# A change to a kernel

A Trainium2 kernel in raw Bass. Each change is traced through the code before it is run; then its result is given, and at the end why.

## The inputs

From the reference program:

~~~python
D_MODEL = 1024
BATCH = 1
SEQ = 1024
DEPTH = 1
DEC_BATCH = 1
DEC_SEQ = 32
PAST_LEN = 512
CHUNK = 64
N_HEADS = 16
N_KV_HEADS = 4
HEAD_DIM = 64
GROUP = N_HEADS // N_KV_HEADS
ROT_DIM = HEAD_DIM // 4
ROPE_THETA = 500000.0
WINDOW = 128
WIN_CHUNKS = WINDOW // CHUNK
ATTN_SCALE = HEAD_DIM ** -0.5
LRU_WIDTH = D_MODEL
LRU_BLOCKS = 16
LRU_BLOCK_DIM = LRU_WIDTH // LRU_BLOCKS
LRU_C = 8.0
CONV_W = 4
D_FF = -(-8 * D_MODEL // (3 * 256)) * 256
Q_W = N_HEADS * HEAD_DIM
KV_W = N_KV_HEADS * HEAD_DIM
N_IN = Q_W + 2 * KV_W + 2 * LRU_WIDTH + 2 * D_MODEL
IN_SPLITS = (Q_W, Q_W + KV_W, Q_W + 2 * KV_W, Q_W + 2 * KV_W + LRU_WIDTH, Q_W + 2 * KV_W + 2 * LRU_WIDTH)
RMS_EPS = 1e-6
NEG_INF = -1e30
kernel_name = "hybrid_swa_sink_rglru_streaming_step"
_drawn_inputs = setup_inputs
def setup_inputs(seed: int = 0) -> dict:
    key = jax.random.key(seed)
    ks = jax.random.split(key, 26)
    f32 = jnp.float32
    nrm = lambda k, shape, s: jax.random.normal(k, shape, f32) * s
    u = jax.random.uniform(ks[16], (DEPTH, LRU_WIDTH), f32, minval=0.9, maxval=0.999)
    base = u ** (1.0 / LRU_C)
    lru_lambda = jnp.log(base) - jnp.log1p(-base)
    return {
        "x_prompt": nrm(ks[0], (BATCH, SEQ, D_MODEL), 1.0),
        "x_sample": nrm(ks[1], (DEC_BATCH, DEC_SEQ, D_MODEL), 1.0),
        "cache_k": nrm(ks[2], (DEPTH, DEC_BATCH, WINDOW, N_KV_HEADS, HEAD_DIM), 1.0),
        "cache_v": nrm(ks[3], (DEPTH, DEC_BATCH, WINDOW, N_KV_HEADS, HEAD_DIM), 1.0),
        "state_conv": nrm(ks[4], (DEPTH, DEC_BATCH, CONV_W - 1, LRU_WIDTH), 1.0),
        "state_lru": nrm(ks[5], (DEPTH, DEC_BATCH, LRU_WIDTH), 0.5),
        "attn_norm": 1.0 + nrm(ks[6], (DEPTH, D_MODEL), 0.05),
        "w_in": nrm(ks[7], (DEPTH, D_MODEL, N_IN), D_MODEL ** -0.5),
        "q_norm": 1.0 + nrm(ks[8], (DEPTH, HEAD_DIM), 0.05),
        "k_norm": 1.0 + nrm(ks[9], (DEPTH, HEAD_DIM), 0.05),
        "sinks": nrm(ks[10], (DEPTH, N_HEADS), 0.5),
        "conv_w": nrm(ks[11], (DEPTH, CONV_W, LRU_WIDTH), CONV_W ** -0.5),
        "conv_b": nrm(ks[12], (DEPTH, LRU_WIDTH), 0.01),
        "w_rg": nrm(ks[13], (DEPTH, LRU_BLOCKS, LRU_BLOCK_DIM, LRU_BLOCK_DIM), LRU_BLOCK_DIM ** -0.5),
        "b_rg": nrm(ks[14], (DEPTH, LRU_WIDTH), 0.01),
        "w_ig": nrm(ks[15], (DEPTH, LRU_BLOCKS, LRU_BLOCK_DIM, LRU_BLOCK_DIM), LRU_BLOCK_DIM ** -0.5),
        "b_ig": nrm(ks[17], (DEPTH, LRU_WIDTH), 0.01),
        "lru_lambda": lru_lambda,
        "w_attn_out": nrm(ks[18], (DEPTH, Q_W, D_MODEL), Q_W ** -0.5),
        "w_lru_out": nrm(ks[19], (DEPTH, LRU_WIDTH, D_MODEL), LRU_WIDTH ** -0.5),
        "w_o": nrm(ks[20], (DEPTH, D_MODEL, D_MODEL), D_MODEL ** -0.5),
        "ffn_norm": 1.0 + nrm(ks[21], (DEPTH, D_MODEL), 0.05),
        "w_gate_up": nrm(ks[22], (DEPTH, D_MODEL, 2 * D_FF), D_MODEL ** -0.5),
        "w_down": nrm(ks[23], (DEPTH, D_FF, D_MODEL), D_FF ** -0.5),
    }
def setup_inputs(seed=0):
    import zlib
    import numpy as np
    out = dict(_drawn_inputs(seed))
    spreads = {}
    factors = {'q_norm': 8.0, 'sinks': 64.0, 'b_rg': 23.002, 'b_ig': 8.0}
    for name, (base, spread) in spreads.items():
        noise = np.random.default_rng([zlib.crc32(name.encode()), seed]).standard_normal(out[name].shape)
        drawn = base * np.exp(spread * noise) if base else spread * noise
        out[name] = __import__('jax').numpy.asarray(drawn.astype(out[name].dtype))
    for name, factor in factors.items():
        out[name] = (out[name] * factor).astype(out[name].dtype)
    return out
~~~

## The kernel

This version passes the check below. Parts that the changes do not touch are left out, as marked.

~~~python
import math
from contextlib import ExitStack
import numpy as np
import concourse.bass as bass
from concourse import mybir
D = 1024
SEQ, DEC = 1024, 32
T = SEQ + DEC
PAST = 512
CHUNK, WINDOW, HD, KVH = 64, 128, 64, 4
ROT, THETA = HD // 4, 500000.0
FF = 2816
# ... lines 13 to 27 left out
SIDE_MM = 4 * 3 * KC * NB
START_MM, SLOT_MM, LATE_MM = 66, 11, 6
RING_A = 4
(V_G1, V_G2, V_W0, V_W1, V_W2, V_W3, V_CB, V_BR, V_BI, V_LAM, V_S0, V_S1, V_S2, V_H0, V_SP, V_NSP) = range(16)
NV_IN, NV = 14, 16
C_ID, C_ONE, C_BLK, C_PERM, C_VEC = 0, P, 2 * P, 3 * P, 4 * P
C_GAIN = C_VEC + KC * NV_IN
C_SINK = C_GAIN + 2
C_END = C_SINK + D // P
HT = 32
def unit_shape(u):
    if u == AU - 1:
        return DEC, KV_CACHED + DEC, SEQ
    return CHUNK, min(u + 1, 2) * CHUNK, u * CHUNK
class Count:
    def __init__(self):
        self.at, self.reg = 0, None
    def add(self, n=1):
        self.at += n
    def enter(self, reg, first, per):
        self.entry, self.first, self.per, self.reg = self.at, first, per, reg
        self.at -= per * first
    def leave(self, trips):
        assert self.at == self.entry - self.per * self.first + self.per, "the loop's body advances by `per`"
        self.at, self.reg = self.entry + self.per * trips, None
    def value(self, plus=0):
        return self.at + plus if self.reg is None else self.reg * self.per + (self.at + plus)
class Job:
    def __init__(self, bank, before, after, unit, done):
        self.bank, self.before, self.after, self.unit, self.done = bank, before, after, unit, done
class Plan:
    def __init__(self, job_done, unit_done):
        self.job_done, self.unit_done = job_done, unit_done
        self.uses = [Count() for _ in range(6)]
        self.jobs, self.units, self.bank, self.banks = Count(), Count(), 0, 6
    def ring(self, banks):
        self.bank, self.banks = 0, banks
    def take(self, last=False):
        b = self.bank
        self.bank = (b + 1) % self.banks
        u = self.uses[b]
        if last:
            done = (self.unit_done, self.units.value(1))
        else:
            done = (self.job_done, self.jobs.value(1))
        job = Job(b, u.value(), u.value(1), self.units.value(), done)
        u.add()
        (self.units if last else self.jobs).add()
        return job
def step_mm(i):
    return START_MM + SLOT_MM * i + LATE_MM * (i >= 2)
L_FRONT = 6
FRONT_UNITS = (0, 1, 2, 4, 3, 5)
V_FIRST = 4
JOBS_L = 4 * NB + 4 * NB
KG_DMAS, VG_DMAS = 16 * 4, 16 * 5
PAIR_ROWS = ROT // 2
TURNED = (13, 14, 17, 20, 23)
V_PAIR = 12
A_UNIT, B_UNIT, Q_UNIT = (46, 47, 50, 53, 56, 59, 62, 65), 38, (36, 48, 54, 60)
EARLY = [(8 * _g - 2 if _g else 0) + u for _g in range(GROUPS) for u in FRONT_UNITS] + [30, 31, 34, 35, 36, 37]
SIDE_UNIT = len(EARLY)
for _g in range(GROUPS):
    EARLY += [A_UNIT[2 * _g], B_UNIT + 2 * _g, B_UNIT + 2 * _g + 1, A_UNIT[2 * _g + 1]]
    EARLY += [Q_UNIT[_g + 1], Q_UNIT[_g + 1] + 1] if _g < GROUPS - 1 else []
EARLY_N = len(EARLY)
WLO_UNITS, WAO_UNITS = (12, 20, 28, 32), (51, 57, 63, 66)
WO_UNIT, FF_UNIT = 68, 68 + KC
HALF = T // 2
QB = HALF // 2
KQ = 4
SLOTS = 4
PRODUCTS = 7
F_TILES = FF // P
LRU_OUT, ATTN_OUT, OUT, GATE_UP, DOWN = 0, 1, 2, 3, 4
DOWN_ROWS = (4, 4, 3)
PHASES = DOWN + len(DOWN_ROWS)
PAIRS = (KC // 2, KC // 2, KC // 2, F_TILES) + (KC // 2,) * len(DOWN_ROWS)
PHASE_FIRST = tuple(sum(PAIRS[:t]) for t in range(PHASES + 1))
N_PAIRS = PHASE_FIRST[PHASES]
# ... lines 108 to 114 stand in the diff
HIGHS = ((0, 1, 2, 4, 5, 3, 6), (0, 1, 4, 5, 2, 3, 6), (0, 1, 2, 5, 4, 3, 6), (1, 0, 5, 2, 3, 4, 6)) + ((0, 1, 4, 5, 2, 3, 6),) * 3
MERGED_LRU = 3 * PAIRS[LRU_OUT]
X_LOADED = {ATTN_OUT: 32, DOWN: 64, DOWN + 1: 96, DOWN + 2: 128}
def phase_of(p):
    return max(t for t in range(PHASES) if PHASE_FIRST[t] <= p)
def by_rows(t):
    return t in (LRU_OUT, ATTN_OUT) or t >= DOWN
def chunks_of(t):
    return DOWN_ROWS[t - DOWN] if t >= DOWN else KQ
def products_of(p):
    return len(PLAIN_ORDER) if p == PLAIN else PRODUCTS
def in_fp32(p, r):
    t = phase_of(p)
    return p == PLAIN or p == X_FIRST[t] and r in FP32[t]
SPLIT = [(p, r) for p in range(N_PAIRS) for r in range(products_of(p)) if not in_fp32(p, r)]
SPLIT_AT = {pr: i for i, pr in enumerate(SPLIT)}
ENDED = [sum(2 * products_of(q) for q in range(p)) for p in range(N_PAIRS + 1)]
SPLITS = [sum(q < p for q, _ in SPLIT) for p in range(N_PAIRS + 1)]
def ended(p, r, n=1):
    return ENDED[p] + 2 * r + n + 1
def nth(p):
    return p - (p > PLAIN)
def nth_low(t, k):
    return PRODUCTS * t + LOWS[t].index(k) + 1
def nth_high(t, k):
    return PRODUCTS * t + HIGHS[t].index(k) + 1
def two_loads(t):
    return t in (LRU_OUT, ATTN_OUT, PHASES - 1)
def loads(p):
    return 16 * sum(1 + two_loads(phase_of(q)) for q in range(p % 2, p + 1, 2))
def res_loads(p):
    def bufs(q):
        t = phase_of(q)
        return {LRU_OUT: (q % 2,), ATTN_OUT: (0, 1), OUT: (int(q == PHASE_FIRST[OUT] + 1),), GATE_UP: ()}.get(t, ((q - PHASE_FIRST[DOWN]) % 2,))
    return {b: 16 * sum(b in bufs(q) for q in range(p + 1)) for b in bufs(p)}
def w_high_after():
    at = {(0, 3): SPLIT[:SLOTS]}
    for s in range(SLOTS, len(SPLIT)):
        p, r = SPLIT[s - SLOTS]
        made, k = SPLIT[s]
        first = made - 1
        if first in X_FIRST[1:]:
            if k in (1, 2, 3):
                p, r = first, k + 2
            elif k == 0 and first == X_FIRST[GATE_UP]:
                p, r = first, 0
        at.setdefault((p, r), []).append(SPLIT[s])
    return at
def squares_at(p, r):
    i = p - PHASE_FIRST[OUT]
    if i < 2:
        return ()
    if r < 2:
        return tuple((PHASE_FIRST[OUT] + 2 * i - 4, 2 * r + k) for k in range(2))
    return ((PHASE_FIRST[OUT] + 2 * i - 3, r - 3),) if r > 2 else ()
def x_high_after():
    at = {(0, 0): [(LRU_OUT, 2)], (0, 1): [(LRU_OUT, 4), (LRU_OUT, 5)], (0, 2): [(LRU_OUT, 3)], (0, 4): [(LRU_OUT, 6)]}
    for t in range(1, PHASES):
        f = X_FIRST[t]
        if t == GATE_UP:
            order = {(f, 0): (5, 2), (f, 1): (3,), (f, 2): (4,), (f, 4): (6,)}
        elif t == OUT:
            order = {(f - 1, 0): (0,), (f - 1, 1): (1,), (f, 0): (2, 5), (f, 1): (4, 3), (f, 4): (6,)}
        else:
            order = {(f - 1, 0): (0,), (f - 1, 1): (1,), (f - 1, 4): (4,), (f - 1, 5): (5,),
                     (f, 0): (2,), (f, 1): (3,), (f, 4): (6,)}
        for pr, ks in order.items():
            at.setdefault(pr, []).extend((t, k) for k in ks)
    return at
def down_unit(i, half):
    return FF_UNIT + (8 + 6 * i if i < FFI - 1 else 64) + half
def build(nc, small_in, x_in, cs_in, w_in, kc_in, vc_in, y_out, kp_out, vp_out, ks_out, vs_out, tail_out):
    f32, f32r = mybir.dt.float32, mybir.dt.float32r
    ALU, ACT, AX = mybir.AluOpType, mybir.ActivationFunctionType, mybir.AxisListType
    kt_dram = nc.dram_tensor("kt_scratch", [KVH * HD, KW], f32, kind="Internal").ap()
    v_dram = nc.dram_tensor("v_scratch", [T, KVH * HD], f32, kind="Internal").ap()
    mb_dram = nc.dram_tensor("mb_scratch", [KC, P, T], f32, kind="Internal").ap()
    ta_dram = nc.dram_tensor("ta_scratch", [KC, P, T], f32, kind="Internal").ap()
    tb_dram = nc.dram_tensor("tb_scratch", [KC, P, T], f32, kind="Internal").ap()
    o_dram = nc.dram_tensor("o_scratch", [KC, P, T], f32, kind="Internal").ap()
# ... lines 195 to 201 left out
    with ctx:
# ... lines 203 to 304 left out
        def t2_of(t):
            return t2raw[:, :, :] if t == LRU_OUT else quarter(t, 0, 1)
# ... lines 307 to 388 left out
        def _(pool):
# ... lines 390 to 441 left out
            def w_sum(p, i):
                q = p - 1 - (p - 1 == PLAIN)
                if i == 0:
# ... lines 445 to 447 left out
                    elif in_fp32(q, 1):
                        pool.wait_ge(mm_done, ended(q, 1))
                    a, b, op = w_quarter(p, 1, 0), w_quarter(p, 1, 1), ALU.add
                elif i == 1:
# ... lines 452 to 454 left out
                    elif p:
                        pool.wait_ge(wlo_done, SPLIT_AT[q, 5] + 1)
                    a, b, op = w_sum_of(p, 0), w_quarter(p, 0, 0), ALU.subtract
                elif i == 2:
# ... lines 459 to 472 left out
            for p in range(N_PAIRS):
# ... lines 474 to 476 left out
                for r in range(PRODUCTS):
                    late = p == X_FIRST[t] + 1 and r == 1
# ... lines 479 to 487 left out
        def _(pe):
# ... lines 489 to 525 left out
            def raw_block(u, n):
                job = plan.take(last=n == NB - 1)
                pe.wait_ge(wg01_done[u], KC)
                for k in range(KC):
                    if k == 0:
                        pe.wait_ge(x_in_s[n], 16)
                    elif k == KC // 2 and n == 0:
# ... lines 533 to 683 left out
            def x_ready(t, k):
                if k in (1, 2, 3, 6):
                    pe.wait_ge(xsum_done, 4 * t + {1: 1, 2: 2, 3: 3, 6: 4}[k])
                elif t == LRU_OUT:
                    pe.wait_ge(prod_done, KC)
                elif t == OUT:
                    pe.wait_ge(merged, MERGED_LRU + {0: 8, 4: 16, 5: 15}[k])
                elif t == GATE_UP:
# ... lines 692 to 699 left out
            def bank_free(p, r, n):
                if p == PLAIN + 1:
                    pe.wait_ge(plain_done, (3, 1, 5, 7)[r] + n)
                elif p:
                    pe.wait_ge((c11_done, c12_done, u2_done, c21_done)[r], 2 * nth(p) - 1 + n)
            def pair(p):
                t = phase_of(p)
                for r in range(PRODUCTS):
# ... lines 708 to 711 left out
                    else:
                        pe.wait_ge(wlo_done, SPLIT_AT[p, r] + 1)
                        if p == X_FIRST[t] + (r in FP32[t]):
                            low_done(t, r)
                    for n in range(2):
# ... lines 717 to 729 left out
                        for j, (lhs, rhs) in enumerate(parts):
                            i = mm(out, lhs, rhs, start=j == 0 and r < 4, stop=j == len(parts) - 1, skip_group_check=True)
                        i.then_inc(mm_done, 1)
            def sumsq2(h):
                if h == 0:
                    pe.wait_ge(ssum_done, 8 * PAIRS[OUT])
# ... lines 736 to 740 left out
            def plain_pair(p):
                last = 2 * PLAIN
                pe.wait_ge(wg_done, KC)
                for r, (kh, m, h) in enumerate(PLAIN_ORDER):
# ... lines 745 to 747 left out
                    elif r == 1:
                        sumsq2(0)
                        pe.wait_ge(c12_done, last)
                    elif r == 2:
                        sumsq2(1)
                        pe.wait_ge(c11_done, last)
                    elif r == 3:
# ... lines 755 to 773 left out
        def _(act):
# ... lines 775 to 909 left out
            def q_root(g):
                for j, (rows, units) in enumerate(((slice(0, P), slice(0, AU - 1)), (slice(0, 2 * DEC), slice(AU - 1, AU)))):
# ... lines 912 to 929 left out
            def load_group(g, part):
# ... lines 931 to 940 left out
                for j, (dst, src) in list(enumerate(keys + values))[part]:
# ... lines 942 to 1045 left out
            def x_high(t, k):
                if k in (1, 2, 3, 6):
                    act.wait_ge(xsum_done, 4 * t + {1: 1, 2: 2, 3: 3, 6: 4}[k])
                elif t == LRU_OUT:
                    act.wait_ge(prod_done, KC)
                elif t == OUT:
                    act.wait_ge(acc_copied, 1)
                    act.wait_ge(merged, MERGED_LRU + {0: 8, 4: 16, 5: 15}[k])
                elif t == GATE_UP:
# ... lines 1055 to 1061 left out
            def splits_done(t):
                act.wait_ge(xlo_done, nth_low(t, LOWS[t][-1]))
                act.wait_ge(mm_done, ended(X_FIRST[t], PRODUCTS - 1))
            def copy_back(p):
                t = phase_of(p)
                if t == ATTN_OUT:
                    act.wait_ge(merged, MERGED_LRU + 4)
                else:
                    act.wait_ge(c21_done, 2 * nth(p) + 2)
                splits_done(t)
                f(acc[:, 0:2, :], res[0], ACT.Copy).then_inc(acc_copied, 1)
            def x1_square(p, i):
                done, m, h = ((c22_done, 1, 1), (c11_done, 0, 0), (c12_done, 0, 1), (c21_done, 1, 0))[i]
                for n in range(2):
                    j = 8 * (p - PHASE_FIRST[OUT]) + 2 * i + n
                    act.wait_ge(done, 2 * nth(p) + n + 1)
                    if j >= 3:
                        act.wait_ge(ssum_done, j - 2)
                    elif j == 0:
                        act.wait_ge(acc_copied, 2)
                        act.wait_ge(zero_done, 1)
                    row = acc[:, 2 * (p - PHASE_FIRST[OUT]) + m, :]
                    f(x1sq[:, j % 3, :], row[:, piece(h, n)], ACT.Square).then_inc(x1sq_done, 1)
            def evict(p, r):
                t, fp = phase_of(p), p - PLAIN
                if r == 0:
                    par = fp % 2 if t == GATE_UP else 0
                    for n in range(2):
                        act.wait_ge(mm_done, ended(p, 0, n))
                        if t == GATE_UP and fp >= 2:
                            act.wait_ge(h_stored[par], 32 * (fp // 2))
                        elif p == PHASE_FIRST[DOWN]:
                            act.wait_ge(h_stored[0], 32 * (F_TILES // 2))
                        elif t == LRU_OUT and p:
                            act.wait_ge(merged, 3 * p)
                        elif t in (ATTN_OUT, OUT):
                            act.wait_ge(merged, MERGED_LRU + min(4 * (p - PHASE_FIRST[ATTN_OUT]), 4 * PAIRS[ATTN_OUT]))
                        f(u2(par, n), bank[BANKS[0][n]][:, 0:QB], ACT.Copy, scale=0.5 if t == OUT else 1.0)\
                            .then_inc(s1_done, 1)
                if t == OUT:
                    for q, i in squares_at(p, r):
                        x1_square(q, i)
                if t == GATE_UP and r == 4:
                    for n in range(2):
                        act.wait_ge(mm_done, ended(p, 4, n))
                        act.wait_ge(h0_done, fp)
                        f(gate(0, n), bank[BANKS[4][n]][:, 0:QB], ACT.Silu).then_inc(c11_done, 1)
                if t == GATE_UP and r == 5:
                    for n in range(2):
                        act.wait_ge(c12_done, 2 * nth(p) + n + 1)
                        f(gate(1, n), gate(1, n), ACT.Silu).then_inc(silu_done, 1)
            def scale_weights():
                act.wait_ge(praw_in[PLAIN % 2], loads(PLAIN))
                w = praw[PLAIN % 2][:, :].rearrange("p (m c n) -> p m c n", m=2, n=P)
                for c in range(KC):
                    f(w[:, :, c, :], w[:, :, c, :], ACT.Identity, scale=vt[:, c, V_G2:V_G2 + 1]).then_inc(wg_done, 1)
            def plain_evict():
                for h in range(2):
                    for n in range(2):
                        act.wait_ge(ssall_done, 2 * h + n + 1)
                        f(ssum[:, piece(h, n)], bank[6 + n][:, 0:QB], ACT.Sqrt, scale=1.0 / D, bias=EPS).then_inc(std2_done, 1)
                for h in (1, 0):
                    for n in range(2):
                        act.wait_ge(plain_done, (5, 1)[h] + n)
                        f(gate(h, n), gate(h, n), ACT.Silu).then_inc(plain_silu, 1)
                    if h:
                        x_high(GATE_UP, 1)
                        x_high(GATE_UP, 0)
            w_after, x_after = w_high_after(), x_high_after()
            act.wait_ge(unit_done, EARLY_N)
            x_high(LRU_OUT, 0)
            x_high(LRU_OUT, 1)
            act.wait_ge(ot_done, AU * GROUPS)
            for i in range(2):
                act.wait_ge(ot_stored[i], 32)
            for i in range(NB):
                act.wait_ge(t_stored[i], 16 * 2 * KC)
            for p in range(N_PAIRS):
                if p == PLAIN:
                    plain_evict()
                    continue
                for r in range(PRODUCTS):
                    ready = [made for made in w_after.get((p, r), ()) if made == (p, r + SLOTS) and r == 0]
# ... lines 1145 to 1156 stand in the diff
        @block.vector
        def _(dve):
            plan = Plan(job_done, unit_done)
            V = nc.vector
            stt = V.scalar_tensor_tensor
            steps = [0]
            def vec(ins):
                ins.then_inc(vec_done, 1)
                steps[0] += 1
                dve.wait_ge(vec_done, steps[0])
            dve.wait_ge(small_in_s, 32)
            vec(V.tensor_copy(vt[:, :, 0:NV_IN], vec_in))
            vec(V.tensor_scalar(vt[:, :, V_BR:V_BI + 1], vec_in[:, :, V_BR:V_BI + 1], 0.5, None, ALU.mult))
            vec(V.tensor_scalar(nsink[:, :], sink, -1.0, None, ALU.mult))
            dve.wait_ge(sp_act, 2)
            e1, s1, s2, q1 = spt[:, 1, :], spt[:, 2, :], spt[:, 3, :], spt[:, 4, :]
            vec(V.tensor_scalar(s2, e1, 2.0, None, ALU.add))
            vec(V.reciprocal(q1, s2))
            vec(V.tensor_tensor(s1, e1, q1, ALU.mult))
            vec(V.tensor_tensor(s2, s1, s1, ALU.mult))
            vec(V.tensor_scalar(q1, s2, 1.0 / 15, None, ALU.mult))
            for n in (13, 11, 9, 7, 5, 3):
                vec(stt(q1, q1, 1.0 / n, s2, ALU.add, ALU.mult))
            vec(stt(q1, q1, 1.0, s1, ALU.add, ALU.mult))
            vec(V.tensor_scalar(s1, vec_in[:, :, V_LAM], -1.0, 0.0, ALU.mult, ALU.max))
            vec(stt(s1, q1, 2.0, s1, ALU.mult, ALU.add))
            vec(V.tensor_scalar(vt[:, :, V_SP], s1, 4.0, None, ALU.mult))
            vec(V.tensor_scalar(vt[:, :, V_NSP], s1, -4.0, None, ALU.mult))
            def chunk_sum(n, c0, c1, j):
                dve.wait_ge(xsq_done, 2 * n + (c1 + 3) // 4)
                k = (c1 - c0) // 2
                while k > 1:
                    half = xsq[:, n, c0:c0 + k, :]
                    vec(V.tensor_tensor(half, half, xsq[:, n, c0 + k:c0 + 2 * k, :], ALU.add))
                    k //= 2
                V.tensor_tensor(xsum[:, j, :], xsq[:, n, c0, :], xsq[:, n, c0 + 1, :], ALU.add).then_inc(xchunk_done, 1)
            def rstd(n):
                dve.wait_ge(xstd_done, n + 1)
                V.reciprocal(xstd[:, n, :], xstd[:, n, :]).then_inc(xrec_done, 1)
            def norm(n, chunks):
                dve.wait_ge(xrow_done, n + 1)
                for c in chunks:
                    i = n * KC + c
                    if i >= 4:
                        dve.wait_ge(xlp_done, i - 3)
                    stt(x32[:, c % 4, :], acc[:, c, blk(n)], vt[:, c, V_G1:V_G1 + 1], (aux0, aux1)[n % 2][:, 0:BW],
                        ALU.mult, ALU.mult).then_inc(x32_done, 1)
            def scale_raw(u, n, job):
                wait(dve, *job.done)
                dve.wait_ge(xrec_done, n + 1)
                ps, c0 = bank[job.bank], CONV - 1 + n * BW
                if n < NB - 1:
                    V.tensor_tensor(xp[:, u, c0:c0 + BW], ps[:, 0:BW], xstd[:, n, :], ALU.mult).then_inc(free[job.bank], 1)
                else:
                    V.tensor_tensor(xp[:, u, c0:SX0], ps[:, 0:BW - DEC], xstd[:, n, 0:BW - DEC], ALU.mult)
                    V.tensor_tensor(xp[:, u, SX1:XPW], ps[:, BW - DEC:BW], xstd[:, n, BW - DEC:BW], ALU.mult)\
                        .then_inc(free[job.bank], 1)
            raw_jobs = [[plan.take(last=n == NB - 1) for n in range(NB)] for u in range(2)]
            chunk_sum(0, 0, KC // 2, 0)
            chunk_sum(0, KC // 2, KC, 1)
            dve.wait_ge(raw_loaded[1], 16)
            for c in range(KC):
                V.tensor_scalar(wg[:, 1, c * P:(c + 1) * P], wraw[:, 1, c * P:(c + 1) * P], vt[:, c, V_G1:V_G1 + 1], None, ALU.mult)\
                    .then_inc(wg01_done[1], 1)
            chunk_sum(1, 0, KC, 2)
            rstd(0)
            norm(0, range(0, 4))
            rstd(1)
            norm(0, range(4, KC))
            chunk_sum(2, 0, KC, 3)
            norm(1, range(0, 4))
            rstd(2)
            norm(1, range(4, KC))
            for n in range(NB):
                scale_raw(0, n, raw_jobs[0][n])
            norm(2, range(KC))
            for n in range(NB):
                scale_raw(1, n, raw_jobs[1][n])
            def skip(jobs, per_unit=NB):
                for n in range(jobs):
# ... lines 1237 to 1240 left out
            def lru_front(g, first):
# ... lines 1242 to 1251 left out
                for i in range(2):
# ... lines 1253 to 1257 left out
                    for j in range(CONV):
                        w = vg[:, i, V_W0 + j:V_W0 + j + 1]
                        for s, (dst, src) in enumerate(streams(i, j, xc)):
# ... lines 1261 to 1327 left out
            def q_inverse(g):
                for j, (rows, units) in enumerate(((slice(0, P), slice(0, AU - 1)), (slice(0, 2 * DEC), slice(AU - 1, AU)))):
                    dve.wait_ge(qroot_done, 2 * g + j + 1)
                    V.reciprocal(qinv[rows, 0, units, :], qroot[rows, units, :]).then_inc(qinv_done, 1)
                for j, (rows, units) in enumerate(((slice(0, P), slice(0, AU - 1)), (slice(0, 2 * DEC), slice(AU - 1, AU)))):
# ... lines 1333 to 1395 left out
            def part_low(t, k):
                dve.wait_ge(xhi_done, nth_high(t, k))
                if t == LRU_OUT and k == 6:
                    dve.wait_ge(mm_done, ended(0, 6))
                n = chunks_of(t)
                V.tensor_tensor(xl[k][:, 0:n, :], x_part(t, k), xh[k][:, 0:n, :].bitcast(f32), ALU.subtract)\
                    .then_inc(xlo_done, 1)
            def low_done(t, k):
                dve.wait_ge(xlo_done, nth_low(t, k))
            def used(t, k):
                low_done(t, k)
                if k in FP32[t]:
                    dve.wait_ge(mm_done, ended(X_FIRST[t], k))
            def x_sum(t, i):
                q = [[quarter(t, r, c) for c in range(2)] for r in range(2)]
                t2 = t2_of(t)
                if t == LRU_OUT:
# ... lines 1413 to 1415 left out
                elif t == OUT:
# ... lines 1417 to 1419 left out
                elif t == GATE_UP:
# ... lines 1421 to 1425 left out
                if i == 1 and t != LRU_OUT:
                    used(t, 1)
                elif i > 1:
# ... lines 1429 to 1447 left out
            def plain_pair():
# ... lines 1449 to 1452 left out
                x_sum(GATE_UP, 0)
# ... lines 1454 to 1456 left out
                part_low(GATE_UP, 1)
                x_sum(GATE_UP, 1)
                part_low(GATE_UP, 0)
# ... lines 1460 to 1464 left out
                x_sum(GATE_UP, 2)
# ... lines 1466 to 1475 left out
            def add_squares(p, r):
                for q, i in squares_at(p, r):
                    for n in range(2):
                        add_square(8 * (q - PHASE_FIRST[OUT]) + 2 * i + n)
            def x_unused(t):
                low_done(t, LOWS[t][-1])
                dve.wait_ge(mm_done, ended(X_FIRST[t], PRODUCTS - 1))
            def first_sums(p, scale, nres):
                par = (p - PLAIN) % 2 if phase_of(p) == GATE_UP else 0
# ... lines 1485 to 1495 left out
            def combine_gated(p, r):
# ... lines 1497 to 1500 left out
                b = p % 2 if t == LRU_OUT else 0
# ... lines 1502 to 1506 left out
                for n in range(2):
# ... lines 1508 to 1513 left out
                    else:
                        dst, u = ((u4(0, n), u4(0, n)), None, (u4(0, n), u2(0, n)), (u2(0, n), u2(0, n)))[r - 3]
                        if r == 5:
                            dve.wait_ge((merged, gated_done)[t], 3 * p + 1 if t == LRU_OUT else 3 * (p - PAIRS[0]) + 1)
# ... lines 1518 to 1524 left out
                if t == ATTN_OUT:
# ... lines 1526 to 1532 left out
            def combine_added(p, r):
                t = phase_of(p)
                i = p - PHASE_FIRST[OUT] if t == OUT else PAIRS[OUT] + p - PHASE_FIRST[DOWN]
                (b, loaded), = res_loads(p).items()
                scale = 0.5 if t == OUT else 1.0
                if r == 2:
                    first_sums(p, scale, i)
                    dve.wait_ge(res_in[b], loaded)
                    dve.wait_ge(u4_done, 2 * nth(p) + 2)
                    for m, h, u in ((1, 1, u4(0)), (0, 1, u2(0)), (1, 0, u2(0))):
                        a = res[b][:, m, toks(h)]
                        V.tensor_tensor(a, a, flat(u), ALU.add).then_inc(v_done, 1)
                    return
                m, h = ((1, 1), (0, 0), (0, 1), (1, 0))[r - 3]
                done = (c22_done, c11_done, c12_done, c21_done)[r - 3]
                for n in range(2):
                    dve.wait_ge(mm_done, ended(p, r, n))
                    if r != 4:
                        dve.wait_ge(v_done, 3 * i + {3: 1, 5: 2, 6: 3}[r])
                    a = res[b][:, m, piece(h, n)]
                    if p == X_FIRST[OUT] + 1 and r == 3:
                        x_unused(t)
                    dst = acc[:, 2 * i + m, piece(h, n)] if t == OUT and p != X_FIRST[OUT] else a
                    stt(dst, bank[BANKS[r][n]][:, 0:QB], scale, a, ALU.mult, ALU.add).then_inc(done, 1)
                if t == OUT and r >= 4:
                    add_squares(p, r - 1)
                    if r == 6:
                        add_squares(p, 6)
            def combine_hidden(p, r):
                fp = p - PLAIN
                par = fp % 2
                if r == 2:
                    first_sums(p, 1.0, 0)
                    return
                done = (c22_done, c11_done, c12_done, c21_done)[r - 3]
                if r != 4:
                    for n in range(2):
                        dve.wait_ge(mm_done, ended(p, r, n))
                        if r == 3:
                            dve.wait_ge(u4_done, 2 * nth(p) + n + 1)
                        if r == 5:
                            dve.wait_ge(h1_done, fp)
                        dst = (u4(par, n), None, gate(1, n), u2(par, n))[r - 3]
                        V.tensor_tensor(dst, bank[BANKS[r][n]][:, 0:QB], (u4(par, n), None, u2(par, n), u2(par, n))[r - 3],
                                        ALU.add).then_inc(done, 1)
                if r == 6:
                    dve.wait_ge(silu_done, 2 * fp)
                    dve.wait_ge(c22_done, 2 * nth(p) + 2)
                    V.tensor_tensor(u4(par), u4(par), gate(1), ALU.mult).then_inc(h1_done, 1)
                    dve.wait_ge(c11_done, 2 * nth(p) + 2)
                    dve.wait_ge(c21_done, 2 * nth(p) + 2)
                    V.tensor_tensor(u2(par), u2(par), gate(0), ALU.mult).then_inc(h0_done, 1)
            def combine(p, r):
                (combine_gated, combine_gated, combine_added, combine_hidden, combine_added)[min(phase_of(p), DOWN)](p, r)
            for g in range(GROUPS):
                group(g, g == GROUPS - 1)
                if g == 0:
                    x_sum(LRU_OUT, 0)
            x_sum(LRU_OUT, 1)
            for p in range(N_PAIRS):
                if p == PLAIN:
                    plain_pair()
                    continue
                t = phase_of(p)
                first = p == X_FIRST[t]
                nxt = t + 1 if p + 1 == PHASE_FIRST[t + 1] and t + 1 not in (GATE_UP, PHASES) else None
                if p == PHASE_FIRST[OUT] + 2:
                    for done in (c22_done, c11_done, c12_done, c21_done):
                        dve.wait_ge(done, 2 * nth(p))
                    V.memset(ssum, 0.0).then_inc(zero_done, 1)
                if t == OUT:
                    add_squares(p, 0)
                    add_squares(p, 1)
                if nxt:
                    x_sum(nxt, 0)
                    part_low(nxt, 0)
                second = p == X_FIRST[t] + 1
                if first and t == LRU_OUT:
                    part_low(t, 0)
                    x_sum(t, 2)
                    part_low(t, 1)
                elif first:
                    part_low(t, 2)
# ... lines 1616 to 1630 stand in the diff
                    part_low(t, 3)
                combine(p, 4)
                if first and t in (ATTN_OUT, OUT):
                    part_low(t, 4)
                combine(p, 5)
                if nxt == OUT:
                    x_sum(nxt, 1)
                elif nxt:
                    x_sum(nxt, 2)
                if first:
                    part_low(t, 5 if t in (ATTN_OUT, OUT) else 4)
                combine(p, 6)
                if nxt == OUT:
                    x_sum(nxt, 2)
        @block.sync
        def _(sp):
            sp.dma_start(small1[:, :], small_in[:, 0:C_BLK]).then_inc(small_in_s, 16)
            sp.dma_start(small2[:, :], small_in[:, C_VEC:C_END]).then_inc(small_in_s, 16)
            def load_unit(i, u):
                sp.dma_start(wraw[:, u, :], w_in[EARLY[2 * i + u]]).then_inc(raw_loaded[u], 16)
            load_unit(0, 0)
            for half in range(2):
                c4 = slice(4 * half, 4 * half + 4)
                sp.dma_start(acc[:, c4, blk(0)], x_in[:, c4, blk(0)]).then_inc((x_in_s[0], x_half_s)[half], 16)
            load_unit(0, 1)
            for n in range(1, NB):
                sp.dma_start(acc[:, :, blk(n)], x_in[:, :, blk(n)]).then_inc(x_in_s[n], 16)
            for i in range(1, EARLY_N // 2):
                for u in range(2):
                    if i == 1:
                        sp.wait_ge(wg01_done[u], KC)
                    else:
                        sp.wait_ge(split_done, 8 * i + 4 * u - 12)
                    load_unit(i, u)
                if i == 1:
                    for j in range(2):
                        sp.dma_start(gains[j * HD:(j + 1) * HD, :], turned(small_in[:, C_GAIN:C_SINK])[j]).then_inc(gains_loaded, 16)
                    for j in range(2):
                        sp.dma_start(kt_dram[:, SEQ:SEQ + KV_CACHED].rearrange("(i s a b) t -> s i a b t", i=2, s=2, b=PAIR_ROWS)[j],
                                     kc_in[:, WINDOW - KV_CACHED:WINDOW].rearrange("(i a s b) t -> s i a b t", i=2, s=2, b=PAIR_ROWS)[j])                    .then_inc(kv_stored, 16)
                    sp.dma_start(ks_out[:, 0:WINDOW - DEC], kc_in[:, DEC:WINDOW]).then_inc(kv_stored, 16)
                    sp.dma_start(vs_out[0:WINDOW - DEC, :], vc_in[DEC:WINDOW, :]).then_inc(kv_stored, 16)
                if i == V_PAIR + 1:
                    sp.wait_ge(unit_done, 2 * V_PAIR)
                    for j in range(2):
                        sp.dma_start(cs[j * HD:(j + 1) * HD, :, :].rearrange("p k t -> p (k t)"),
                                     turned(cs_in.rearrange("p k t -> p (k t)"))[j]).then_inc(cs_loaded, 16)
            def load_pair(p):
                t, b = phase_of(p), p % 2
                i = p - PHASE_FIRST[t]
                if p == 0:
                    sp.wait_ge(rope_done, 6 + 6 * GROUPS)
                    for k in range(2):
                        sp.wait_ge(k_stored[k], 16 * 8)
                elif p == 1:
                    sp.wait_ge(unit_done, EARLY_N)
                else:
                    sp.wait_ge(wlo_done, SPLITS[p - 1])
                    plain = [r for r in range(products_of(p - 2)) if in_fp32(p - 2, r)]
                    if plain:
                        sp.wait_ge(mm_done, ended(p - 2, plain[-1]))
                if not by_rows(t):
                    u = WO_UNIT + 2 * i
                    if t == GATE_UP:
                        j, c = divmod(i, 2)
                        u = FF_UNIT + (6 * j - 2 if j else 0) + 2 * c
                    sp.dma_start(praw[b][:, :].rearrange("p (u c) -> p u c", u=2),
                                 w_in[u:u + 2].rearrange("u p c -> p u c")).then_inc(praw_in[b], 16)
                    return
                c0 = i % 2 * UW // 2
                dst = praw[b][:, :].rearrange("p (i c) -> p i c", i=4)
                if t < OUT:
                    units = [u + i // 2 for u in (WLO_UNITS, WAO_UNITS)[t]]
                else:
                    units = [down_unit(sum(DOWN_ROWS[:t - DOWN]) + j, i // 2) for j in range(DOWN_ROWS[t - DOWN])]
                whole, step = len(units) - two_loads(t), units[1] - units[0]
                sp.dma_start(dst[:, 0:whole, :],
                             w_in[units[0]:units[whole - 1] + 1:step, :, c0:c0 + UW // 2].rearrange("i p c -> p i c"))\
                    .then_inc(praw_in[b], 16)
                if two_loads(t):
# ... lines 1711 to 1713 left out
            def x_unused(t):
                sp.wait_ge(xlo_done, nth_low(t, LOWS[t][-1]))
                sp.wait_ge(mm_done, ended(X_FIRST[t], PRODUCTS - 1))
            def load_x(t):
                x_unused(t - 1)
                if t == ATTN_OUT:
# ... lines 1720 to 1722 left out
                else:
                    i0, n, src = sum(DOWN_ROWS[:t - DOWN]), DOWN_ROWS[t - DOWN], h_dram
# ... lines 1725 to 1732 left out
            def at_lru_out(p):
# ... lines 1734 to 1743 left out
                if p + 1 < PHASE_FIRST[ATTN_OUT]:
# ... lines 1745 to 1750 left out
            def at_attn_out(p):
                i = p - PHASE_FIRST[ATTN_OUT]
# ... lines 1753 to 1764 left out
            def store_x1(p):
                i = p - PHASE_FIRST[OUT]
# ... lines 1767 to 1771 left out
            def at_out(p):
                i = p - PHASE_FIRST[OUT]
                if i == 0:
                    sp.wait_ge(merged, MERGED_LRU + 4 * PAIRS[ATTN_OUT])
# ... lines 1776 to 1781 left out
                elif i == 3:
# ... lines 1783 to 1791 left out
            def at_down(p):
                i = p - PHASE_FIRST[DOWN]
                if i == 0:
                    for b in range(2):
                        sp.wait_ge(h_stored[b], 32 * (F_TILES // 2))
                    sp.wait_ge(x1_stored, 16 * PAIRS[OUT])
# ... lines 1798 to 1810 left out
            for p in range(N_PAIRS):
# ... lines 1812 to 1814 left out
                elif PLAIN < p <= PHASE_FIRST[DOWN]:
                    store_hidden(fp - 1)
                if t != GATE_UP:
                    (at_lru_out, at_attn_out, at_out, None, at_down)[min(t, DOWN)](p)
                if p + 2 < N_PAIRS:
                    load_pair(p + 2)
                if p == 1:
                    load_x(ATTN_OUT)
                if fp == 12:
                    load_x(DOWN)
                if DOWN <= t < PHASES - 1 and p == PHASE_FIRST[t] + 1:
                    load_x(t + 1)
            last = N_PAIRS - 1
            b = (last - PHASE_FIRST[DOWN]) % 2
# ... lines 1829 to 1832 left out
            for i in range(2):
                n = N_PAIRS - 1 - PHASE_FIRST[DOWN]
# ... lines 1835 to 1841 left out
            sp.wait_ge(x1_stored, 16 * PAIRS[OUT])
# ... lines 1843 to 1942 left out
~~~

## The check

Each version is built for the chip and then run in the instruction-level simulator with its race detector on. The run must end, and the outputs must be finite and agree with the reference within bounds. A version can fail by a data race, a semaphore race, a deadlock, NaN or inf, wrong values, a read of memory that it has not written, or a refusal by the build. The simulator fills memory that was never written with NaN and refuses most reads of bytes that still belong to an earlier tile. The race detector takes semaphore waits and drains, with what follows from them, as order. Queue order serves between TensorE's matmuls and transposes, except in the row-tile case below; on another engine it does not order a compute instruction's write after an earlier compute instruction's read, whatever the distance. It also counts as data races, when nothing orders them, two engines on one PSUM bank and 32-partition quadrant, reads included; two matmuls from different row tiles of one tiling mode into one bank and quadrant; and two Pool instructions in which different Q7 cores both read or both write the same 16 partitions, the cores being counted from each operand's start partition. A wait on an engine's compute instruction covers its earlier compute instructions. Most reads of SBUF or PSUM bytes last written under another tensor's name are refused, padding included.

## Change 1, to the kernel above

~~~diff
--- before.py
+++ after.py
@@ -108,7 +108,7 @@
 PLAIN = PHASE_FIRST[GATE_UP]
 PLAIN_ORDER = ((0, 0, 0), (0, 0, 1), (0, 1, 1), (0, 1, 0), (1, 0, 1), (1, 1, 1), (1, 0, 0), (1, 1, 0))
 PLAIN_BANKS = {(0, 0): 2, (1, 1): 0, (0, 1): 4, (1, 0): 6}
-FP32 = ((0, 1, 2, 3, 4, 5, 6), (2, 3, 4, 5, 6), (2, 3, 4, 5, 6), (0, 2, 3, 4, 5, 6)) + ((2, 3, 4, 5, 6),) * 3
+FP32 = ((0, 1, 2, 3, 4, 5, 6), (2, 3, 4, 5, 6), (2, 3, 4, 5, 6), (3, 4, 5, 6)) + ((2, 3, 4, 5, 6),) * 3
 X_FIRST = tuple(f + (f == PLAIN) for f in PHASE_FIRST[:PHASES])
 BANKS = ((0, 1), (4, 5), (2, 3), (6, 7), (0, 1), (4, 5), (6, 7))
 LOWS = ((0, 1, 2, 3, 4, 5, 6),) * 3 + ((1, 0, 2, 3, 4, 5, 6),) + ((0, 1, 2, 3, 4, 5, 6),) * 3
@@ -1145,12 +1145,14 @@
                     for made in ready:
                         w_high(*made)
                     evict(p, r)
-                    for made in w_after.get((p, r), ()):
+                    for i, made in enumerate(w_after.get((p, r), ())):
                         if made not in ready:
                             w_high(*made)
+                        if i == 0 and r == 1 and p - 1 == X_FIRST[ATTN_OUT]:
+                            copy_back(p - 1)
                     for made in x_after.get((p, r), ()):
                         x_high(*made)
-                    if r == 0 and p - 1 in (X_FIRST[ATTN_OUT], X_FIRST[OUT]):
+                    if r == 0 and p - 1 == X_FIRST[OUT]:
                         copy_back(p - 1)
                     if p == PLAIN - 1 and r == 3:
                         scale_weights()
@@ -1616,15 +1618,19 @@
                 elif second:
                     part_low(t, 6 if t in (ATTN_OUT, OUT) else 5)
                 combine(p, 2)
-                if nxt:
+                if nxt and t < DOWN:
                     part_low(nxt, 1)
                 if first:
                     if t == LRU_OUT:
                         part_low(t, 2)
                     x_sum(t, 3)
-                elif second and t not in (ATTN_OUT, OUT):
+                elif second and t == LRU_OUT:
                     part_low(t, 6)
                 combine(p, 3)
+                if nxt and t >= DOWN:
+                    part_low(nxt, 1)
+                elif second and t in (GATE_UP, DOWN, DOWN + 1, DOWN + 2):
+                    part_low(t, 6)
                 if nxt and nxt != OUT:
                     x_sum(nxt, 1)
                 if first:
~~~

### Trace

1. The diff, hunk by hunk.
- Hunk 1: `FP32[GATE_UP]` goes from (0,2,3,4,5,6) to (3,4,5,6). It touches `SPLIT`, `SPLIT_AT`, `SPLITS`, `w_high_after`, `wlo_done` counts, the weight slots, `low_done` on PE and `used` on DVE.
- Hunk 2: on ACT, `copy_back(X_FIRST[ATTN_OUT])` moves from the end of r=0 to r=1, after the first `w_high`. It touches `acc[:,0:2]`, `res[0]`, `acc_copied`, `merged`, `xlo_done`.
- Hunk 3: on DVE, `part_low(nxt,1)` for t≥DOWN and `part_low(t,6)` for GATE_UP and DOWN phases move from before `combine(p,3)` to after it. It touches the `xlo_done` order, `xhi_done`, `xl[1]`, `xl[6]`.

2. Numbers. PAIRS = (4,4,4,22,4,4,4); PHASE_FIRST = (0,4,8,12,34,38,42,46); PLAIN = 12; X_FIRST = (0,4,8,13,34,38,42). SPLIT held: pairs 1-3 (21), (4,0),(4,1), pairs 5-7, (8,0),(8,1), pairs 9-11, then (13,1), (14,0).. The new list has (13,0),(13,1),(13,2),(14,0).. With s0 = 21+2+21+2+21 = 67: (13,0)=67, (13,1)=68, (13,2)=69, (14,0)=70, (14,1)=71, (14,2)=72, (14,3)=73, (14,4)=74.

3. New `w_high_after` placement, default key `SPLIT[s-4]`:
- (13,0) at (11,3), (13,1) at (11,4), (13,2) at (11,5).
- (14,0): `k == 0 and first == X_FIRST[GATE_UP]` gives (13,0).
- (14,1..3): key (13,3),(13,4),(13,5).
- (14,4): default SPLIT[70] = (14,0).
Is the ACT issue order still the SPLIT order? 67,68,69 in pair 11, 70 at (13,0), 71-73 at (13,3..5), 74 at (14,0): ascending, so counts on a per-split semaphore still match `SPLIT_AT`. Slot reuse: split 70 reuses the slot of 66 = (11,6), 71 that of (13,0), 73 that of (13,2); each is issued after the ACT step of that product. The wait inside `w_high` is left out.

4. Does ACT wait too early for weights of pair 13? Before the change (13,1) was split 67, issued at (11,3). Now (13,0) takes that place. Both are made from `praw[1]` for pair 13, loaded by `load_pair(13)`, issued at p=11, behind `wlo_done >= SPLITS[12]` = 67. That needs splits 0..66 finished, the last being (11,6), issued on ACT at key (11,2). This precedes (11,3), so there is no direct cycle. Product 1 uses `w_quarter(p,1,0)+w_quarter(p,1,1)` style sums from Pool; which product takes which sum is left out.

5. Product (13,2) at (11,5) may need a Pool sum `w_sum(13,i)`. For p=13, q = 12-1 = 11. The printed waits are `mm_done` on fp32 products of q and `wlo_done >= SPLIT_AT[11,5]+1` = 66, which is met before (11,3). The waits for i=2 and i=3 are left out. The plain pair uses `praw[0]` with `scale_weights` at (11,3), which comes after `w_high(13,0)` in ACT order. `scale_weights` waits for load 12, issued before load 13 on SP. ACT now blocks on load 13 at (11,3) after `evict(11,3)`. SP's steps before `load_pair(13)` are `at_out(11)`, whose i=3 branch is left out; the earlier split (13,1) sat at this same key and needed the same load, so the dependency edge ACT(11,3)→load 13 is unchanged in position.

6. Pair 14's Pool sums, q=13: `in_fp32(13,1)` is false both before and after. The `elif p:` branch uses `SPLIT_AT[q,5]`; (13,5) remains fp32, so it must be caught by the left-out branch above it, and its status is unchanged. Products 0 and 2 of q=13 change status; any `in_fp32(q,·)` test follows automatically, and (13,0),(13,2) now exist in `SPLIT_AT`, so no missing key arises. `load_pair(15)` waits `wlo_done >= SPLITS[14]` = 70 and `mm_done >= ended(13,6)`, covering both kinds of reader of `praw[1]`.

7. PE now runs `low_done(3,0)` at (13,0) and `low_done(3,2)` at (13,2), since `p == X_FIRST[t] + (r in FP32[t])`. `nth_low(3,0)` = 21+2 = 23, made in `plain_pair` by `part_low(GATE_UP,0)`. That waits `xhi_done >= nth_high(3,0)` = 23, issued in `plain_evict` at h=1 after `plain_done >= 5,6`. All of it lies before pair 13. `nth_low(3,2)` = 24: DVE runs `part_low(3,2)` at the start of p=13, waiting `nth_high(3,2)` = 21+4 = 25. ACT issues `x_high(3,5)`, `x_high(3,2)` at key (13,0), after `evict(13,0)` (needs matmul (13,0)) and `w_high(14,0)`.

8. Does `w_high(14,0)` at (13,0) block `x_high(3,2)`? It needs slot (11,6) free and `praw[0]` for pair 14. `load_pair(14)` waits `SPLITS[13]` = 67 and `ended(12,7)`: the plain pair only. `x_high(3,2)` waits `xsum_done >= 14`, from `x_sum(3,1)` in `plain_pair`. PE at (13,2) also needs `bank_free(13,2)`: `plain_done >= 5+n`. None depends on (13,2), so the chain resolves. `used(3,0)` and `used(3,2)` drop their `mm_done` wait: the fp32 matmul that read the raw x part no longer exists, and `low_done` covers DVE's read, with ACT's read covered through `xhi_done`.

9. Hunk 2. `w_after[(5,1)]` holds SPLIT entry four after (5,1), which is (5,5): one entry, i=0, so `copy_back(4)` runs exactly once, and `acc_copied` still reaches 1 and then 2 at (9,0). Its waits are unchanged: `merged >= 16`, `xlo_done >= 14`, `ended(4,6)`. Moving it later satisfies these no worse. Who waits for `acc_copied >= 1`? `x_high(OUT,·)`, first at (7,0), later on ACT. The SP reload of `res[0]` in `at_attn_out` and DVE's writes to `acc` for pair 5 are in left-out lines. If DVE waits for it in `combine_gated(5,r)`, the ACT work ahead of it is `w_high(5,5)` and `evict(5,1)` (empty for ATTN_OUT, r=1). `w_high(5,5)` needs matmul (5,1), which needs `bank_free` on `c12_done` of pair 4 and `wlo_done` for the split (5,1), whose `w_high` ACT issued at (4,3). That closes the cycle question on the printed lines.

10. Hunk 3, order of `xlo_done`. At second pairs of GATE_UP and DOWN the sequence is still low 5 and then low 6. PE needs low 3 at (second,3), low 6 at (second,6). `combine(p,3)` needs matmul (p,3), which does not need low 6; low 6 follows and precedes `combine(p,4)`. At nxt pairs 37 and 41: low 0, then low 1 now just before `x_sum(nxt,1)`, whose `used(t,1)` waits `xlo_done` for it. It is issued earlier on the same queue and waited for by count, so both the order and the visibility hold. For t<DOWN, and LRU_OUT second, positions are unchanged; pair 33 (t=GATE_UP, nxt=DOWN) takes the first branch. No pair is both nxt and second, so the `elif` drops nothing. Each phase still makes seven increments in LOWS order. Reuse of `xl[6]`: the next phase's overwrite comes later, and a later write of `xl[1]` is still gated by `xhi_done`.

11. Numerics: two more products go through the high/low split used by pairs 14-33, with the same weights and x parts, so error stays of that size.

12. Weighing. No fault follows from the printed lines. The riskiest new access is the early split of (13,2) at ACT key (11,5), ahead of `plain_evict`, together with PE's new wait for low 2 at (13,2). The latter is closed by `part_low(t, 2)` at the start of p=13 and `x_high` at (13,0); the former rests on `load_pair`'s wait `SPLITS[p - 1]`, with Pool's waits for later sums left out, where a deadlock would be the likeliest failure. The forecast is a pass.

Verdict before the run: it passes the check (chance of passing: 77 in 100).

### Result

The version passed the check.

## Why change 1 passed

A near version deadlocked:

~~~text
DeadlockException: Deadlock detected!
simulate(): machine quiescent with 14 timeline(s) still parked — deadlock:
  Core 0: DVE waits for PE, PE waits for DVE.
  Core 0: DVE is stuck at I-19624 (EventSemaphore, just before kernel.py:1578): product_done (Sem194) is 194 and must be >= 195. PE I-8212 (Matmult, kernel.py:491) would add 1, but comes 12 instructions after I-8200, where PE is stuck; 451 more instructions would add to it.
  Core 0: PE is stuck at I-8200 (EventSemaphore, just before kernel.py:491): x_part_low (Sem197) is 25 and must 
~~~

From that version to this one:

~~~diff
--- before.py
+++ after.py
@@ -109,5 +109,5 @@
 PLAIN_ORDER = ((0, 0, 0), (0, 0, 1), (0, 1, 1), (0, 1, 0), (1, 0, 1), (1, 1, 1), (1, 0, 0), (1, 1, 0))
 PLAIN_BANKS = {(0, 0): 2, (1, 1): 0, (0, 1): 4, (1, 0): 6}
-FP32 = ((0, 1, 2, 3, 4, 5, 6), (2, 3, 4, 5, 6), (2, 3, 4, 5, 6), (3, 4, 6)) + ((2, 3, 4, 5, 6),) * 3
+FP32 = ((0, 1, 2, 3, 4, 5, 6), (2, 3, 4, 5, 6), (2, 3, 4, 5, 6), (3, 4, 5, 6)) + ((2, 3, 4, 5, 6),) * 3
 X_FIRST = tuple(f + (f == PLAIN) for f in PHASE_FIRST[:PHASES])
 BANKS = ((0, 1), (4, 5), (2, 3), (6, 7), (0, 1), (4, 5), (6, 7))
~~~

The weak point is PE's wait `if p == X_FIRST[t] + (r in FP32[t]): low_done(t, r)`. A product taken out of `FP32[GATE_UP]` needs its x low part already at pair 13. DVE must therefore make that part before it waits on the same product or a later one. This rule comes from the code.

Products 0 and 2 meet it. Low 0 (count 23) is made in `plain_pair`, and low 2 (24) by `elif first: part_low(t, 2)` ahead of `combine(p, 2)`. Lows 3 to 6 are issued after a DVE wait on their own product or a later one at pair 13 (`combine_hidden` has no DVE step at r=4, but low 4 follows `combine(p, 5)`), so `(3, 4, 5, 6)` keeps exactly those in fp32.

The near version drops 5. The message's names likely stand for `mm_done` and `xlo_done`. `ENDED[13]` = 12·14 + 16 = 184, so 194 is `ended(13, 4)` and 195 is `ended(13, 5, 0)`, DVE's wait in `combine_hidden`. The 452 increments left (646 − 194) match the message's 1 plus 451.

PE holds 25 (lows 1, 0, 2, 3) and needs `nth_low(3, 5)` = 27 if its `low_done`, whose body is left out, counts as DVE's does; the message is cut before that value. Low 4 follows `combine(p, 5)` and low 5 comes at the start of pair 14, so PE and DVE wait on each other. With 5 in `FP32`, PE's wait falls at pair 14, product 5. A chip run of either version: not run.

The trace in hindsight. Steps 7 and 8 decided it: they placed PE's new waits for lows 0 and 2 (23, 24) after their producers. The trace never noted that products 3 to 6 could not be moved.

Step 7 is false in "at h=1 after `plain_done >= 5,6`": `(5, 1)[h] + n` at h=1 gives 1 and 2. The conclusion is unaffected.

Steps 3, 5, 6 and 9 rested on left-out waits in `w_high`, `w_sum`, `at_out` and `at_attn_out`. Step 8 passed over the left-out GATE_UP waits of `x_high(3,5)`, issued just before `x_high(3,2)`. The pass settles, for the simulator, the doubts about splitting (13,2) at (11,5) and about the later `copy_back`.

To carry over. When a table entry moves an in-order engine's wait to an earlier trip, as removing a product from `FP32` does, find the increment that meets it in the producer's program order. Confirm that no wait on that same product or a later one stands ahead of it there.
